# A change to a kernel

A Trainium2 kernel in raw Bass. Each change is traced through the code before it is run; then its result is given, and at the end why.

## The inputs

From the reference program:

~~~python
D_MODEL = 1024
BATCH = 1
SEQ = 256
DEPTH = 2
HEAD_DIM = 64
A_WIDTH = D_MODEL // 2
A_HEADS = A_WIDTH // HEAD_DIM
CHUNK = 128
B_WIDTH = D_MODEL // 2
CONV_WIDTH = 31
IN_WIDTH = 2 * A_WIDTH + 2 * B_WIDTH
ATTN_HEADS = D_MODEL // HEAD_DIM
DILATED_PATTERNS = ((128, 1), (512, 4), (2048, 16))
BLOCK = 128
ROPE_THETA = 10000.0
D_FF = 2816
FFN_CONV_WIDTH = 3
EPS = 1e-6
NEG = -1e30
DEPTH_2 = 1
N_BRANCH = 3
BRANCH_WIDTH = 512
SSM_HEADS = 8
SSM_HEAD_DIM = 64
SSM_INNER = 512
SSM_GROUPS = 2
SSM_STATE = 128
SSM_CONV = 4
SSD_CHUNK = 128
SSM_XBC = SSM_INNER + 2 * SSM_GROUPS * SSM_STATE
SB_HEADS = 4
SB_HEAD_DIM = 128
SB_INNER = 512
SB_BLOCK = 128
GDN_HEADS = 4
GDN_HEAD_DIM = 128
GDN_INNER = 512
GDN_CONV = 4
GDN_CHUNK = 64
MOE_GROUPS = 4
EXPERTS_PER_GROUP = 8
N_EXPERTS = 32
MOE_TOP_K = 2
EXPERT_FF = 512
MOE_BLOCK = 128
IN_SPLITS = (SSM_INNER, SSM_XBC, SSM_HEADS, 3 * SB_INNER, 3 * GDN_INNER, GDN_HEADS, GDN_HEADS, GDN_INNER, N_BRANCH * D_MODEL)
def setup_inputs(seed=0):
    out = dict(first_inputs(seed))
    for name, value in second_inputs(seed + 1).items():
        if name != "x":
            out[name + "_2"] = value
    return out
def setup_inputs(seed=0):
    import zlib
    import numpy as np
    out = dict(_drawn_inputs(seed))
    spreads = {}
    factors = {'even_b_in': 2.859,
     'even_v_ln_g': 6.631,
     'even_v_ln_b': 7.511,
     'even_b_s': 4.526,
     'even_conv_ln_g': 4.176,
     'even_conv_ln_b': 5.17,
     'odd_norm_g': 6.122,
     'ffn_norm_g': 2.906,
     'ffn_conv_b': 2.672,
     'norm_mix_2': 7.35,
     'norm_ffn_2': 6.083,
     'ssm_conv_b_2': 32.589,
     'ssm_d_2': 64.0,
     'ssm_norm_2': 29.573,
     'sb_q_norm_2': 8.0,
     'sb_k_norm_2': 8.0,
     'gdn_norm_2': 8.0,
     'b_group_2': 64.0,
     'b_router_2': 8.0}
    for name, (base, spread) in spreads.items():
        noise = np.random.default_rng([zlib.crc32(name.encode()), seed]).standard_normal(out[name].shape)
        drawn = base * np.exp(spread * noise) if base else spread * noise
        out[name] = jnp.asarray(drawn.astype(out[name].dtype))
    for name, factor in factors.items():
        out[name] = (out[name] * factor).astype(out[name].dtype)
    return out
~~~

## The kernel

This version passes the check below. Parts that the changes do not touch are left out, as marked.

~~~python
from contextlib import ExitStack
import numpy as np
import concourse.bass as bass
from concourse import mybir
F32 = mybir.dt.float32
F32R = mybir.dt.float32r
I32 = mybir.dt.int32
ALU = mybir.AluOpType
ACT = mybir.ActivationFunctionType
AX = mybir.AxisListType.X
ds = bass.ds
P = 128
T = 256
NT = T // P
D = 1024
KD = D // P
# ... lines 17 to 25 left out
RING = 4
ADA0 = 24
E = 32
EG = 4
# ... lines 30 to 35 stand in the diff
QKV1 = OUT0 + KD + 3 * KF
ADA1 = QKV1 + 3 * KD
OUT1 = ADA1 + 48 - ADA0
BLOCK2 = OUT1 + KD + 3 * KF
# ... lines 40 to 58 left out
def const_arrays():
# ... lines 60 to 78 left out
    out = {
        "eps": np.full((P, 1), EPS), "one": np.ones((P, 1)), "ones": np.ones((P, P)),
        "ident": j == t, "mean512": np.full((P, P), 1.0 / HALF),
# ... lines 82 to 87 left out
        "iota": np.tile(np.arange(P) % SLOTS, (P, 1)), "iota_e": np.tile(np.arange(E), (P, 1)),
# ... lines 89 to 103 left out
    def __call__(self, sem, k=1):
# ... lines 105 to 108 left out
class Arena:
    def __init__(self, tensor, size):
        self.t, self.at, self.size = tensor, 0, size
    def take(self, n):
        self.at += n
        assert self.at <= self.size, self.at
        return self.t[:, self.at - n:self.at]
def program(nc, A, out):
    cols, ncols = col_layout()
    consts = const_arrays()
    ctx = ExitStack()
    with ctx:
        def sb(name, shape, dt=F32):
            return ctx.enter_context(nc.sbuf_tensor(name, shape, dt))
        def sem(name):
            return ctx.enter_context(nc.semaphore(name))
        x = sb("x", [P, KD, T])
        h = sb("h", [P, KD, T])
        sq = sb("sq", [P, KD, T])
        rs = sb("rs", [P, 4, T])
        cat = sb("cat", [P, KD, T])
        ring = sb("ring", [P, RING, D])
        colp = sb("colp", [P, ncols])
        nconst = sum(v.shape[1] for v in consts.values())
        cst = sb("cst", [P, nconst])
        rows = sb("rows", [P, NROWS])
        mod = sb("mod", [P, 48])
# ... lines 136 to 141 stand in the diff
            K[name] = cst[:, at:at + v.shape[1]]
            at += v.shape[1]
        def col(name, i=0, n=1):
            a = cols[name][0] + i
# ... lines 146 to 149 left out
        with ExitStack() as first_block:
            def sb1(name, shape, dt=F32, stack=first_block):
                return stack.enter_context(nc.sbuf_tensor(name, shape, dt))
            w_hi, w_lo = sb1("w_hi", [P, RING, D], F32R), sb1("w_lo", [P, RING, D], F32R)
            r_hi, r_lo = sb1("r_hi", [P, KD, T], F32R), sb1("r_lo", [P, KD, T], F32R)
            with ExitStack() as mixers:
                MIXERS = 14016
                mixers_t = sb1("mixers", [P, MIXERS], stack=mixers)
# ... lines 158 to 164 stand in the diff
        consts_loaded = sem("consts_loaded")
        extra_loaded = sem("extra_loaded")
        panel_loaded = [sem(f"panel_loaded{b}") for b in range(RING)]
        panel_done = sem("panel_done")
# ... lines 169 to 206 left out
        mod_copied = sem("mod_copied")
        stored = sem("stored")
        events = {}
        def ev(name):
# ... lines 211 to 217 stand in the diff
            ap = (of or S2).take(n)
            names = "abcd"[:len(shape)]
            return ap if len(shape) == 1 else ap.rearrange(
                f"p ({' '.join(names)}) -> p {' '.join(names)}", **{k: s for k, s in zip(names[1:], shape[1:])})
        xb = buf(8, T)
        zs = buf(KH, T)
        gq = buf(12, T)
        gg = buf(KH, T)
        sq_kv = buf(12, T)
        ybr = buf(12, T)
        spin, spl, spe = buf(NT, 12), buf(NT, 12), buf(NT, 12)
        adt = buf(NT, 12)
        beta, beta_in, eg, beg, kdec = (buf(NT, 4) for _ in range(5))
        ea = buf(12)
        cums = buf(NT, 24)
        mdec, mdif, gdif = buf(NT, 8), buf(NT, 8), buf(NT, 4)
        qn = buf(1)
        g_kt, g_vt, g_er, g_kb, g_qd, g_dec, g_mt, g_at, g_d, g_dt, g_w, g_ml, g_r2 = (buf(4, T) for _ in range(13))
        g_s = buf(4, P)
        mark = S2.at
        m_xt, m_bt, m_xdd, m_g = buf(NT, HALF), buf(T), buf(HALF), buf(2, T)
        m_er, m_cd, m_h = buf(8, P), buf(8, P), buf(HALF)
        m_seg = cat
        S2.at = mark
        b_vt, b_l, b_lb, b_nk = buf(NT, HALF), buf(4, 3 * P), buf(4, 3 * P), buf(4, 3 * P)
        merged = cat
        BRANCHES = (0, 2, 1)
        gates8, gtmp = xb, zs[:, 0, :]
        gated = sem("gated")
# ... lines 247 to 269 stand in the diff
            def done(self, j=0, it=None, per=RING):
                self.eng.wait_ge(panel_done, self.n + j + 1 if it is None else it * per + (self.n + j + 1))
                return (self.n + j) % RING
# ... lines 273 to 286 left out
        def wait_split(eng, n, it=None):
# ... lines 288 to 291 left out
        a = Arena(mixers_t, MIXERS)
# ... lines 293 to 302 left out
        a = Arena(mixers_t, MIXERS)
# ... lines 304 to 307 left out
        vt1 = a.take(NT * D).rearrange("p (c f) -> p c f", c=NT)
# ... lines 309 to 314 left out
        r1 = a.take(2 * HEADS)
        block = ctx.enter_context(nc.Block())
        def statbank(n):
# ... lines 318 to 323 stand in the diff
        def _(sp):
            seen = Seen()
            n_panels = [0]
            panels_seen = Panels(sp)
            def load_panel(j=None, it=None, per=RING):
                n = n_panels[0] + (j or 0)
                slot = n % RING
# ... lines 331 to 336 left out
                if it is None:
                    src = A["panels"][n, :, :]
                else:
                    src = A["panels"][ds(it * per + n, 1), :, :].rearrange("o p k -> p (o k)")
                sp.dma_start(ring[:, slot, :], src).then_inc(panel_loaded[slot], 16)
# ... lines 342 to 346 left out
            def load_loop(count):
                with sp.Fori(0, count // RING) as it:
# ... lines 349 to 351 left out
            sp.dma_start(x[:, :, :], A["x"]).then_inc(consts_loaded, 16)
            early = 2 + P
            sp.dma_start(cst[:, 0:early], A["consts"][:, 0:early]).then_inc(consts_loaded, 16)
            sp.dma_start(colp[:, :], A["cols"]).then_inc(consts_loaded, 16)
            load_panels(4)
            sp.dma_start(cst[:, early:], A["consts"][:, early:]).then_inc(extra_loaded, 16)
            sp.dma_start(rows[:, :], A["rows"].partition_broadcast(P)).then_inc(extra_loaded, 16)
            sp.dma_start(ws0[:, :, :], A["even_w_s"]).then_inc(extra_loaded, 16)
            sp.dma_start(wsmall[:, :, :], A["w_small"]).then_inc(extra_loaded, 16)
# ... lines 361 to 382 left out
            def load_expert(e, s, before=None):
                if before is not None:
                    sp.wait_ge(M["C"], before)
                for part, dst in ((0, e_wg), (1, e_wu)):
                    sp.dma_start(dst[:, s, :, :].rearrange("p k f -> p (k f)"),
                                 A["experts"][e, part, :, :].rearrange("e p f -> p (e f)")).then_inc(M[f"gu_loaded{s}"], 16)
                if before is not None:
                    sp.wait_ge(M["E"], before)
                sp.dma_start(e_wd[:, s, :, :].rearrange("p k f -> p (k f)"),
                             A["experts"][e, 2, :, :].rearrange("e p f -> p (e f)")).then_inc(M[f"d_loaded{s}"], 16)
            for s in range(2):
                load_expert(slice(s, s + 1), s)
            with sp.Fori(1, E // 2) as it:
                for s in range(2):
                    load_expert(ds(it * 2 + s, 1), s, it * 2 + (s - 1))
            sp.wait_ge(M["flag"], 1)
            more = sp.value_load(flag_i[0:1, 0:1], min_val=0, max_val=1)
            with sp.If(more == 1):
                for p in range(1, PASSES):
                    with sp.Fori(0, E // 2) as it:
                        for s in range(2):
                            load_expert(ds(it * 2 + s, 1), s, it * 2 + (s - 1 + p * E))
            for half in range(2):
                sp.wait_ge(ev("x_out"), 4 * half + 4)
                sp.dma_start(out[:, 4 * half:4 * half + 4, :], x[:, 4 * half:4 * half + 4, :]).then_inc(stored, 16)
            sp.wait_ge(stored, 32)
        @block.tensor
        def _(pe):
# ... lines 411 to 417 left out
            def bank(b, it=None, per=1, later=0):
# ... lines 419 to 427 left out
            def split_matmul(o, w, r, start, stop):
                slot, c = w
                pe.matmul(o, w_hi[:, slot, c], r[0], start=start, stop=False, skip_group_check=True)
                pe.matmul(o, w_hi[:, slot, c], r[1], start=False, stop=False, skip_group_check=True)
                return pe.matmul(o, w_lo[:, slot, c], r[0], start=False, stop=stop, skip_group_check=True)
            def split_linear(b, first=False):
                for i in range(KD):
                    if first:
                        pe.wait_ge(h_ready, seen(h_ready))
                    mm = split_matmul(lin[b][:, 0:T], (b, slice(i * P, (i + 1) * P)), (r_hi[:, i, :], r_lo[:, i, :]),
# ... lines 438 to 446 left out
            def linear(rhs, count, k=KD, first=False):
                for m in range(count):
                    b = split_panel() if rhs is None else panel()
                    bank(b)
# ... lines 451 to 486 left out
            def ffn():
                for j in range(4):
                    b = split_panel(j)
                    bank(b)
                    split_linear(b, first=j == 0)
                with pe.Fori(1, KF // 2) as it:
# ... lines 493 to 649 left out
            def turned(dst, pairs, event):
                for i, s in enumerate(pairs):
                    mm = pe.transpose(dst[:, i * P:(i + 1) * P], s, K["ident"])
                mm.then_inc(event, 1)
# ... lines 654 to 712 left out
            for c in range(NT):
                turned(mixbank(c), [gq[:, 4 + j, c * P:(c + 1) * P] for j in range(4)], ev("g_kt_turned"))
            for c in range(NT):
                pe.wait_ge(ev("g_kt_copied"), c + 1)
                turned(mixbank(c), [gq[:, 8 + j, c * P:(c + 1) * P] for j in range(4)], ev("g_vt_turned"))
            spread(stat, lambda i, c: beta[:, c, i:i + 1], K["ident"]).then_inc(ev("g_beta_ready"), 1)
# ... lines 719 to 737 left out
            for i in range(4):
                for c in range(NT):
                    mm = pe.transpose(stat[:, i, c * P:(c + 1) * P], g_mt[:, i, c * P:(c + 1) * P], K["ident"])
# ... lines 741 to 743 left out
            blocks = [(i, slice(c * P, (c + 1) * P)) for i in range(4) for c in range(NT)]
# ... lines 745 to 772 left out
            for ch in range(4):
                c, o = ch // 2, 64 * (ch % 2)
                s = slice(ch * 64, ch * 64 + 64)
# ... lines 776 to 802 left out
            for c in range(NT):
                turned(mixbank(c), [sq_kv[:, 8 + j, c * P:(c + 1) * P] for j in range(4)], ev("b_vt_turned"))
# ... lines 805 to 807 left out
            def bbank(i):
                return mixbank(i) if i < 2 else statbank(i)
# ... lines 810 to 836 left out
            for c in range(NT):
                for i in range(KD):
                    if c == 0:
                        pe.wait_ge(h_ready, seen(h_ready))
                    mm = pe.matmul(mixbank(0)[:, c * 36:(c + 1) * 36], h[:, i, c * P:(c + 1) * P], wsmall[:, i, 16:52],
                                   start=i == 0, stop=i == KD - 1, skip_group_check=True)
            mm.then_inc(ev("logits_ready"), 1)
            panels.settled()
# ... lines 845 to 853 stand in the diff
            pe.matmul(mixbank(0)[:, E:2 * E], K["ones"], assign[:, 0, :], start=False, stop=True, skip_group_check=True)
            pe.matmul(mixbank(0)[:, 2 * E:3 * E], K["ones"], assign[:, 0, :], start=True, stop=False, skip_group_check=True)
# ... lines 856 to 871 stand in the diff
                        m = half * 4 + j
                        mm = pe.matmul(lin[m // 2][:, (m % 2) * T:(m % 2 + 1) * T], e_yb[64 * half:64 * half + 64, j * P:(j + 1) * P],
# ... lines 874 to 934 stand in the diff
        @block.scalar
        def _(act):
            seen = Seen()
            panels = Panels(act)
            def norm(src, tiles, groups=1, width=D):
# ... lines 940 to 942 left out
            def split_hi(upto):
                for n in range(next_split[0], upto):
                    next_split[0] = n + 1
                    if is_split(n):
                        act.wait_ge(panel_loaded[n % RING], 16 * (n // RING + 1))
                        act.wait_ge(panel_done, n - RING + 1)
                        act.activation(w_hi[:, n % RING, :], ring[:, n % RING, :], ACT.Copy).then_inc(w_hi_ready, 1)
            def split_hi_loop(n, it):
                act.wait_ge(panel_loaded[n % RING], it * 16 + 16 * (n // RING + 1))
                act.wait_ge(panel_done, it * RING + (n - RING + 1))
                act.activation(w_hi[:, n % RING, :], ring[:, n % RING, :], ACT.Copy).then_inc(w_hi_ready, 1)
            def stream_norm(first=False, down=False):
# ... lines 955 to 967 left out
                norm_rest(1, D)
# ... lines 969 to 976 left out
            def take(dst, func=ACT.Copy, **kw):
                b = panels.done()
                act.activation(dst, lin[b][:, 0:T], func, **kw).then_inc(bank_free[b], 1)
# ... lines 980 to 982 left out
            def tap0(dst, b, w, bias):
                act.activation(dst, lin[b][:, 0:T], ACT.Identity, bias=bias, scale=w).then_inc(tap0_done, 1)
            def ffn(l):
# ... lines 986 to 988 left out
                with act.Fori(0, KF // 2) as it:
                    for j in range(4):
# ... lines 991 to 994 left out
                        tap0(ub[:, j, :], b, colp[:, ds(it * 2 + (w2 + tile), 1)], colp[:, ds(it * 2 + (cb + tile), 1)])
# ... lines 996 to 1002 left out
                with act.Fori(0, 4) as it:
# ... lines 1004 to 1017 left out
            with act.Fori(0, ADA0 // 4) as it:
                for j in range(4):
                    b = panels.done(j, it)
                    act.activation(modraw[:, ds(it * 4 + j, 1), :].rearrange("p n c -> p (n c)"), lin[b][:, 0:32], ACT.Copy)\
# ... lines 1022 to 1029 left out
            for j in range(KH):
                act.activation(cat[:, KH + j, :], cv0[:, j, :], ACT.Silu, bias=col("cln_b", j)).then_inc(yb_ready, 1)
# ... lines 1032 to 1040 left out
            for i in range(HEADS + 2):
                if i < HEADS:
# ... lines 1043 to 1045 left out
                    for c, (a0, a1) in enumerate(((0, P), (P, 3 * P))):
# ... lines 1047 to 1049 left out
                if i < HEADS and i % 2 == 1:
                    g = i // 2
                    act.wait_ge(panel_done, panels.n + 3)
                    act.activation(modraw[:, 3 * g:3 * g + 3, :], lin[2 + g % 2][:, 0:96], ACT.Copy)\
                        .then_inc(mod_copied, 1)
                    panels.n += 3
                if i >= 2:
# ... lines 1057 to 1060 left out
                    act.activation(pt1[:, g % 4, :], statbank(g)[:, 0:SC], ACT.Copy).then_inc(pt_copied, 1)
# ... lines 1062 to 1069 left out
            def conv_tiles(dst, count, w, bias, done):
                for n in range(count + 1):
                    if n < count:
                        tap0(dst[:, n, :], panels.done(n), w(n), bias(n))
                    if n:
                        panels.taken(n - 1)
                        ins = act.activation(dst[:, n - 1, :], dst[:, n - 1, :], ACT.Silu)
# ... lines 1077 to 1082 left out
            norm_rest(1, D)
            def shifted(half):
                for k in range(KD):
                    act.wait_ge(ev("h_scaled"), half * KD + k + 1)
                    act.activation(h[:, k, :], h[:, k, :], ACT.Identity, bias=mod[:, 3 * half * KD + k:3 * half * KD + k + 1])\
# ... lines 1088 to 1140 left out
            for n in range(1, 6):
                act.wait_ge(ev("g_w_ready"), n)
                act.activation(g_w, mixp[:, :, :], ACT.Copy).then_inc(ev("g_w_copied"), 1)
                gates(0, 3 + n, 4 + n)
            act.wait_ge(ev("g_wt_ready"), 1)
            act.activation(g_w, mixp[:, :, :], ACT.Copy).then_inc(ev("g_wt_copied"), 1)
# ... lines 1147 to 1166 left out
            act.activation(b_l, b_lb, ACT.Exp).then_inc(ev("b_exp_ready"), 1)
            gates(2, 6, 12)
            gates(1, 0, 12)
            stream_norm()
# ... lines 1171 to 1200 stand in the diff
                first += (POOL_SLOT - first) % RING
                with pool.Fori(0, (end - first + RING - 1) // RING) as it:
                    pool.wait_ge(w_hi_ready, it * RING + (splits_before(first) + 1))
                    pool.tensor_tensor(w_lo[:, POOL_SLOT, :], ring[:, POOL_SLOT, :], w_hi[:, POOL_SLOT, :].bitcast(F32),
                                       ALU.subtract).then_inc(w_split_pool, 1)
        @block.vector
        def _(dve):
            seen = Seen()
            panels = Panels(dve)
            def link(ins):
                ins.then_inc(dve_step, 1)
                dve.wait_ge(dve_step, seen(dve_step))
# ... lines 1213 to 1218 left out
            def split_lo_loop(n, it=None):
# ... lines 1220 to 1223 left out
                dve.tensor_tensor(w_lo[:, n % RING, :], ring[:, n % RING, :], w_hi[:, n % RING, :].bitcast(F32), ALU.subtract)\
                    .then_inc(w_split, 1)
            def split_stream(gain):
                dve.wait_ge(rs_ready, seen(rs_ready))
                at = {}
                for k in range(KD + 2):
# ... lines 1230 to 1237 left out
                    if k >= 2:
                        dve.wait_ge(dve_step, at["hi", k - 2])
                        dve.tensor_tensor(r_lo[:, k - 2, :], h[:, k - 2, :], r_hi[:, k - 2, :].bitcast(F32), ALU.subtract)\
                            .then_inc(h_ready, 1)
            def split_rows(tiles, src):
                link(dve.tensor_copy(r_hi[:, tiles, :], src))
                return dve.tensor_tensor(r_lo[:, tiles, :], src, r_hi[:, tiles, :].bitcast(F32), ALU.subtract)
# ... lines 1245 to 1259 left out
            def ffn(l):
# ... lines 1261 to 1266 left out
                def hidden(t, it, i):
                    return t[:, ds(it * 2 + i, 1), :].rearrange("p k t -> p (k t)")
# ... lines 1269 to 1271 left out
                def hidden_lo(it, i, step):
                    dve.wait_ge(dve_step, it * 8 + step)
                    dve.tensor_tensor(hidden(hid_lo, it, i), sgf[:, i, :], hidden(hid_hi, it, i).bitcast(F32), ALU.subtract)\
                        .then_inc(act_tile, 1)
                with dve.Fori(0, KF // 2) as it:
                    step = base
                    for j in range(4):
# ... lines 1279 to 1281 left out
                        dve.scalar_tensor_tensor(ub[:, j, 1:T], lin[b][:, 0:T - 1], colp[:, ds(it * 2 + (tile + 2 * KF), 1)],
# ... lines 1283 to 1290 left out
                        dve.scalar_tensor_tensor(ub[:, j, 2:T], lin[b][:, 0:T - 2], colp[:, ds(it * 2 + tile, 1)],
# ... lines 1292 to 1306 left out
                with dve.Fori(0, 4) as it:
# ... lines 1308 to 1316 left out
            def centre(src, n):
                dve.wait_ge(mean_ready, n + 1)
                dve.tensor_tensor(xc0, src, mixp[:, 2 * n:2 * n + 1, :].broadcast_to([P, KH, T]), ALU.subtract)\
                    .then_inc(centred, 1)
                dve.wait_ge(centred, n + 1)
            def modulations(first):
                link(dve.tensor_tensor(modraw, modraw, K["diag32"].unsqueeze(1).broadcast_to([P, 24, 32]), ALU.mult))
                link(dve.tensor_reduce(mod[:, first:first + 24], modraw, AX, ALU.add))
                link(dve.tensor_tensor(mod[:, first:first + 24], mod[:, first:first + 24], col("b_ada", first, 24), ALU.add))
            for half in range(2):
                dve.memset(hc0[:, 2 * half:2 * half + 2, 0:PADC], 0.0).then_inc(act_tile, 1)
# ... lines 1328 to 1342 left out
            with dve.Fori(1, CONV) as tap:
                for j in range(KH):
                    dve.wait_ge(conv_step, tap * KH + (j - 3))
                    dve.scalar_tensor_tensor(cv0[:, j, :], hc0[:, j, ds(tap, T)], colp[:, ds(tap * KH + (cols["conv_w"][0] + j), 1)],
                                             cv0[:, j, :], ALU.mult, ALU.add).then_inc(conv_step, 1)
            dve.wait_ge(extra_loaded, 64)
            link(dve.tensor_tensor(wsm0, ws0, K["upto"].unsqueeze(1).broadcast_to([P, 8, P]), ALU.mult))
# ... lines 1350 to 1364 left out
            for half in range(2):
                for c in range(NT):
                    o = 64 * half
# ... lines 1368 to 1370 left out
            dve.tensor_tensor(cat[:, 0:KH, :], xc0, u0, ALU.mult).then_inc(ya_ready, 1)
            dve.wait_ge(ya_ready, 1)
            split_rows(slice(0, KH), cat[:, 0:KH, :]).then_inc(r_split, 1)
# ... lines 1374 to 1379 left out
            for j in range(KH):
                dve.wait_ge(yb_ready, j + 1)
                split_rows(slice(KH + j, KH + j + 1), cat[:, KH + j:KH + j + 1, :]).then_inc(r_split, 1)
# ... lines 1383 to 1479 left out
            dve.tensor_tensor(gdif, cums[:, :, 12:16], cums[:, :, 8:12], ALU.subtract).then_inc(ev("cums_copied"), 1)
# ... lines 1481 to 1505 left out
            for c in range(NT):
                dve.wait_ge(ev("m_xt_turned"), c + 1)
                dve.tensor_tensor(m_xt[:, c, :].rearrange("p (h d) -> p h d", d=HD), mixbank(c).rearrange("p (h d) -> p h d", d=HD),
                                  spl[:, c, 0:8].unsqueeze(2).broadcast_to([P, 8, HD]), ALU.mult).then_inc(ev("m_xt_copied"), 1)
            dve.wait_ge(ev("m_g_ready"), 1)
            link(dve.tensor_copy(m_bt, statbank(0)[:, 0:T]))
            dve.tensor_copy(m_g, statbank(1).rearrange("p (g t) -> p g t", g=2)).then_inc(ev("m_g_copied"), 1)
            dve.wait_ge(ev("m_xt_copied"), 1)
            dve.tensor_tensor(m_xdd.rearrange("p (h d) -> p h d", d=HD), m_xt[:, 0, :].rearrange("p (h d) -> p h d", d=HD),
                              mdec[:, 0, :].unsqueeze(2).broadcast_to([P, 8, HD]), ALU.mult).then_inc(ev("m_xdd_ready"), 1)
# ... lines 1516 to 1529 left out
            for k in range(2):
                ins = dve.tensor_tensor(m_cd[:, 4 * k:4 * k + 4, :], m_er[:, 4 * k:4 * k + 4, :],
                                        xb[:, 6 + k:7 + k, P:T].broadcast_to([P, 4, P]), ALU.mult)
# ... lines 1533 to 1537 left out
            for k in range(2):
                seg = m_seg[:, 4 * k:4 * k + 4, :]
                ins = dve.tensor_tensor(seg, seg, m_g[:, k:k + 1, :].broadcast_to([P, 4, T]), ALU.mult)
# ... lines 1541 to 1556 left out
            def per_head(ap):
                return ap.unsqueeze(2).broadcast_to([P, 4, P])
            def tokens(buf, c):
                return buf[:, 2 * c:2 * c + 2, :].rearrange("p a t -> p (a t)").rearrange("p (h d) -> p h d", h=4)
# ... lines 1561 to 1581 left out
            def masks(name):
                return K[name].unsqueeze(1).broadcast_to([P, 8, P])
# ... lines 1584 to 1592 left out
            link(dve.tensor_tensor(flat(g_dt), masks("ident"), flat(g_dt), ALU.subtract))
# ... lines 1594 to 1596 left out
            dve.tensor_tensor(flat(g_d), masks("ident"), flat(g_d), ALU.subtract).then_inc(ev("g_d_ready"), 1)
            dve.wait_ge(ev("g_d_ready"), 1)
            gate_branch(0, 0)
            for n in range(1, 6):
# ... lines 1601 to 1603 left out
                if n < 5:
                    link(dve.tensor_tensor(flat(g_ml), flat(g_mt), masks(f"lowT{n + 1}"), ALU.mult))
                    dve.wait_ge(ev("g_dd_ready"), n)
                    link(dve.tensor_tensor(g_dt, g_dt, stat[:, :, :], ALU.subtract))
                    dve.tensor_tensor(g_d, g_d, mixp[:, :, :], ALU.subtract).then_inc(ev("g_d_ready"), 1)
                    dve.wait_ge(ev("g_d_ready"), n + 1)
                else:
                    dve.tensor_tensor(g_dt, g_dt, stat[:, :, :], ALU.subtract).then_inc(ev("g_dt_final"), 1)
# ... lines 1612 to 1615 left out
            for ch in range(4):
                c, o = ch // 2, 64 * (ch % 2)
                vn, u = g_ml[o:o + 64, :, c * P:(c + 1) * P], g_kb[o:o + 64, :, c * P:(c + 1) * P]
                if ch:
                    dve.wait_ge(ev("g_ws_ready"), ch)
                    dve.tensor_tensor(vn, u, mixbank(0)[o:o + 64, :].rearrange("p (h d) -> p h d", h=4), ALU.subtract)\
# ... lines 1622 to 1656 left out
            for k in range(2):
                s = slice(2 * k, 2 * k + 2)
                dve.scalar_tensor_tensor(b_lb[:, s, :], zbanks(k), 0.0, b_l[:, s, :], ALU.min, ALU.subtract)
                ins = dve.scalar_tensor_tensor(b_nk[:, s, :], zbanks(k), 0.0, b_l[:, s, :], ALU.max, ALU.add)
            link(ins)
            before = K["before"].unsqueeze(1).broadcast_to([P, 4, P])
# ... lines 1663 to 1666 left out
            for k in range(2):
                s = slice(2 * k, 2 * k + 2)
                ins = dve.tensor_tensor(b_lb[:, s, :], b_lb[:, s, :], zbanks(k), ALU.subtract)
# ... lines 1670 to 1682 left out
            dve.memset(e_dT, 0.0).then_inc(M["dT"], 1)
            dve.memset(e_yb, 0.0).then_inc(M["yb"], 1)
            dve.memset(e_sg, 0.0).then_inc(M["hid"], 1)
            dve.memset(rankp, -1.0)
            dve.memset(wp, 0.0)
            dve.wait_ge(ev("logits_ready"), 1)
            a0 = ROWS["b_route"][0]
            link(dve.tensor_tensor(r_lg, mixbank(0)[:, 0:72].rearrange("p (c n) -> p c n", c=NT),
                                   rows[:, a0:a0 + 36].unsqueeze(1).broadcast_to([P, NT, 36]), ALU.add))
            def wide(ap, n):
                return ap.unsqueeze(2).broadcast_to([P, NT, n])
            def iota(n):
                return K["iota_e"][:, 0:n].unsqueeze(1).broadcast_to([P, NT, n])
            def first_max(onehot, values, best, n):
                link(dve.tensor_reduce(best, values, AX, ALU.max))
                link(dve.tensor_tensor(onehot, values, wide(best, n), ALU.is_equal))
                link(dve.scalar_tensor_tensor(onehot, onehot, -1000.0, iota(n), ALU.mult, ALU.add))
# ... lines 1700 to 1708 stand in the diff
                mask = r_goh[:, c, :].unsqueeze(2).broadcast_to([P, EG, E // EG])
                link(dve.tensor_tensor(dst, v, mask, ALU.mult))
            link(dve.tensor_scalar(r_goh, r_goh, -1.0, -NEG, ALU.add, ALU.mult))
            for c in range(NT):
                dst = r_ml[:, c, :].rearrange("p (g e) -> p g e", g=EG)
                mask = r_goh[:, c, :].unsqueeze(2).broadcast_to([P, EG, E // EG])
                link(dve.tensor_tensor(dst, dst, mask, ALU.add))
            first_max(r_oh1, r_ml, r_m1, E)
            link(dve.scalar_tensor_tensor(r_ml, r_oh1, NEG, r_ml, ALU.mult, ALU.add))
# ... lines 1718 to 1723 stand in the diff
            link(dve.scalar_tensor_tensor(r_rank, ranks, 1.0, assign, ALU.add, ALU.mult))
            link(dve.tensor_scalar(r_rank, r_rank, -1.0, None, ALU.add))
# ... lines 1726 to 1743 stand in the diff
            dve.wait_ge(ev("top_exp"), 1)
            link(dve.tensor_scalar(r_w1, r_e2, 1.0, None, ALU.add))
            link(dve.reciprocal(r_w1, r_w1))
            link(dve.tensor_tensor(r_w1, r_w1, r_pg, ALU.mult))
            link(dve.tensor_tensor(r_w2, r_w1, r_e2, ALU.mult))
            link(dve.tensor_tensor(r_oh1, r_oh1, wide(r_w1, E), ALU.mult))
            link(dve.tensor_tensor(r_oh2, r_oh2, wide(r_w2, E), ALU.mult))
# ... lines 1751 to 1782 stand in the diff
                                         mod[:, 5 * KD + m:5 * KD + m + 1], x[:, m, :], ALU.mult, ALU.add)\
                    .then_inc(ev("x_out"), 1)
def kernel(**inputs):
# ... lines 1786 to 1801 left out
    def columns(w):
        n = w.shape[1] // P
        return w.reshape(KD, P, n, P).transpose(2, 1, 0, 3).reshape(n, P, D)
    def ffn(l):
        up = columns(g["ffn_w_up"][l]).reshape(2, KF, P, D).transpose(1, 0, 2, 3).reshape(2 * KF, P, D)
        return [up, g["ffn_w_down"][l].reshape(KF, P, D)]
# ... lines 1808 to 1810 left out
    stream = [_np.stack(order, axis=1).reshape(8, P, D), even[4:8], even[0:4], ada[0:ADA0], columns(g["even_w_out"][0])]
# ... lines 1812 to 1814 left out
    for i in (0, 2, 1):
        branch = g["w_branch_2"][0][i].reshape(KH, P, 4, T).transpose(2, 1, 0, 3).reshape(4, 1, P, D)
        pairs = gates[i * KD:(i + 1) * KD].reshape(4, 2, P, D)
        stream.append(_np.concatenate([branch, pairs], axis=1).reshape(12, P, D))
    stream.append(columns(g["w_out_2"][0]))
    panels = _np.ascontiguousarray(_np.concatenate(stream, axis=0))
    experts = _np.ascontiguousarray(_np.stack([
        g["w_gate_2"][0].reshape(E, KD, P, HALF).transpose(0, 2, 1, 3).reshape(E, P, KD * HALF),
        g["w_up_2"][0].reshape(E, KD, P, HALF).transpose(0, 2, 1, 3).reshape(E, P, KD * HALF),
        g["w_down_2"][0].reshape(E, KH, P, D).transpose(0, 2, 1, 3).reshape(E, P, KH * D)], axis=1))
# ... lines 1825 to 1844 left out
    return y.transpose(2, 1, 0).reshape(1, T, D)
~~~

## The check

Each version is built for the chip and then run in the instruction-level simulator with its race detector on. The run must end, and the outputs must be finite and agree with the reference within bounds. A version can fail by a data race, a semaphore race, a deadlock, NaN or inf, wrong values, a read of memory that it has not written, or a refusal by the build. The simulator fills memory that was never written with NaN and refuses most reads of bytes that still belong to an earlier tile.

## Change 1, to the kernel above

~~~diff
--- before.py
+++ after.py
@@ -30,6 +30,7 @@
 SLOTS = 64
 PASSES = T // SLOTS
 NE = E * PASSES
+QUAD = 4
 Z0, XBC0, DT0, SB0, GQ0, GAB0, GG0, BR0 = 0, 512, 1536, 1544, 3080, 4616, 4624, 5136
 LN_PANELS = 16
 OUT0 = LN_PANELS + ADA0
@@ -136,6 +137,8 @@
         gains = sb("gains", [P, 2 * KD])
         modraw = sb("modraw", [P, 24, 32])[:, :, :]
         c_act = sb("c_act", [P, KD])
+        wsmall = sb("wsmall", [P, KD, 52])
+        flag_i = sb("flag_i", [P, 1], I32)[:, :]
         ARENA = 33008
         K, at = {}, 0
         for name, v in consts.items():
@@ -158,7 +161,13 @@
             hid_hi, hid_lo = sb1("hid_hi", [P, KF, T], F32R), sb1("hid_lo", [P, KF, T], F32R)
             ub = sb1("ub", [P, 4, T])
             sgf = sb1("sgf", [P, 2, T])
-        arena_t = sb("arena", [P, ARENA])
+        with ExitStack() as second_block:
+            arena_t = sb1("arena", [P, ARENA], stack=second_block)
+        MOE = 27648
+        assert MOE + 2 * NT * D + 2 * NT * QUAD * SLOTS <= ARENA
+        moe_t = sb("moe_arena", [P, MOE])
+        h_tm_hi, h_tm_lo = sb("h_tm_hi", [P, NT, D], F32R), sb("h_tm_lo", [P, NT, D], F32R)
+        e_sel = sb("e_sel", [P, 2, NT, QUAD * SLOTS], F32R)
         lin = [ctx.enter_context(nc.psum_tensor(f"lin{b}", [P, 512], F32)) for b in range(4)]
         stat = ctx.enter_context(nc.psum_tensor("stat", [P, 4, T], F32))
         mixp = ctx.enter_context(nc.psum_tensor("mixp", [P, 4, T], F32))
@@ -211,7 +220,6 @@
             if name not in events:
                 events[name] = sem(name)
             return events[name]
-        wsmall = sb("wsmall", [P, KD, 52])
         S2 = Arena(arena_t, ARENA)
         def buf(*shape, of=None):
             n = int(np.prod(shape))
@@ -247,23 +255,21 @@
         def zbanks(k):
             ps = (mixp, stat)[k][:, :, :].rearrange("p (b a) t -> p b (a t)", b=2)
             return ps[:, :, 0:3 * P]
-        a = Arena(arena_t, ARENA)
+        a = Arena(moe_t, MOE)
         e_wg, e_wu = buf(2, KD, HALF, of=a), buf(2, KD, HALF, of=a)
         e_wd = buf(2, KH, D, of=a)
-        h_tm = buf(NT, D, of=a)
-        e_sel, e_selw = buf(2, NT, SLOTS, of=a), buf(2, NT, P, of=a)
-        e_hg, e_hgT_flat, e_sg, e_hid, e_yb = buf(512, of=a), buf(512, of=a), buf(T, of=a), buf(T, of=a), buf(512, of=a)
-        e_hgT = e_hgT_flat.rearrange("p (j h s) -> p j h s", j=4, h=2)
+        e_selw = buf(2, NT, P, of=a)
+        e_sg, e_hid, e_yb = buf(T, of=a), buf(T, of=a), buf(512, of=a)
+        e_hgT = (cat, h)
         e_dT = buf(512, of=a)
         e_hidT = e_dT[:, 0:T].rearrange("p (j h s) -> p j h s", j=2, h=2)
-        rankp, wp = buf(NT, NE + 2, of=a), buf(NT, NE + 2, of=a)
+        rankp, wp = buf(NT, NE + 2 * QUAD, of=a), buf(NT, NE + 2 * QUAD, of=a)
         r_lg, r_ml, r_oh1, r_oh2, assign, r_rank = (buf(NT, n, of=a) for n in (36, E, E, E, E, E))
         r_goh, r_ge = buf(NT, EG, of=a), buf(NT, EG, of=a)
         r_best, r_at, r_m1, r_m2, r_e2, r_pg, r_w1, r_w2 = (buf(NT, of=a) for _ in range(8))
         r_cnt = buf(1, of=a)
-        flag_i = ctx.enter_context(nc.sbuf_tensor("flag_i", [P, 1], I32))[:, :]
-        M = {n: sem(f"moe_{n}") for n in ("gu_loaded0", "gu_loaded1", "d_loaded0", "d_loaded1", "sel", "selw", "hg", "hgT",
-                                          "silu", "hid", "dT", "yb", "A", "B", "C", "D", "E", "F", "y", "flag")}
+        M = {n: sem(f"moe_{n}") for n in ("gu_loaded0", "gu_loaded1", "d_loaded0", "d_loaded1", "sel", "selw", "hgT",
+                                          "silu", "hid", "dT", "yb", "A", "C", "D", "E", "F", "y", "flag")}
         class Panels:
             def __init__(self, eng):
                 self.eng, self.n, self.free = eng, 0, [0] * 4
@@ -318,6 +324,8 @@
             return stat[:, 2 * (n % 2):2 * (n % 2) + 2, :].rearrange("p a t -> p (a t)")
         def mixbank(n):
             return mixp[:, 2 * (n % 2):2 * (n % 2) + 2, :].rearrange("p a t -> p (a t)")
+        def turn_bank(g):
+            return statbank(g - 1) if g in (1, 2) else mixbank(1)
         def downbank(n):
             return statbank(n) if n < 2 else mixbank(n)
         @block.sync
@@ -845,9 +853,9 @@
             pe.wait_ge(M["dT"], 1)
             for g in range(4):
                 pe.matmul(lin[g][:, :], e_dT[:, 0:P], cst[:, 0:512], start=True, stop=False, skip_group_check=True)
-                if g:
-                    pe.wait_ge(ev("ht_copied"), g)
-                turned(mixbank(1), [h[:, (g % 2) * 4 + j, (g // 2) * P:(g // 2 + 1) * P] for j in range(4)], ev("ht_turned"))
+                if g == 3:
+                    pe.wait_ge(ev("ht_copied"), 1)
+                turned(turn_bank(g), [h[:, (g % 2) * 4 + j, (g // 2) * P:(g // 2 + 1) * P] for j in range(4)], ev("ht_turned"))
             pe.wait_ge(ev("assigned"), 1)
             pe.matmul(mixbank(0)[:, 0:E], K["before"], assign[:, 0, :], start=True, stop=True, skip_group_check=True)
             pe.matmul(mixbank(0)[:, E:2 * E], K["before"], assign[:, 1, :], start=True, stop=False, skip_group_check=True)
@@ -856,16 +864,14 @@
             pe.matmul(mixbank(0)[:, 2 * E:3 * E], K["ones"], assign[:, 1, :], start=False, stop=True, skip_group_check=True)\
                 .then_inc(ev("ranks_ready"), 1)
             pe.wait_ge(ev("ht_copied"), 4)
-            def moe_gather(s):
-                for c in range(NT):
-                    for half in range(2):
-                        mm = pe.matmul(statbank(0)[64 * half:64 * half + 64, :], e_sel[:, s, c, :],
-                                       h_tm[:, c, half * 512:(half + 1) * 512], start=c == 0, stop=c == 1, skip_group_check=True)
+            def moe_gather(quad, part, bank):
+                for j in range(2):
+                    k = slice((2 * part + j) * P, (2 * part + j + 1) * P)
+                    for c in range(NT):
+                        for n, t in enumerate((h_tm_hi, h_tm_lo)):
+                            mm = pe.matmul(bank[:, j * T:(j + 1) * T], t[:, c, k], e_sel[:, quad % 2, c, :],
+                                           start=c == 0 and n == 0, stop=c == 1 and n == 1, skip_group_check=True)
                 mm.then_inc(M["A"], 1)
-            def moe_turn():
-                for j in range(4):
-                    mm = pe.transpose(statbank(1)[:, j * P:(j + 1) * P], e_hg[:, j * P:(j + 1) * P], K["ident"])
-                mm.then_inc(M["B"], 1)
             def moe_combine():
                 for j in range(4):
                     for half in range(2):
@@ -874,61 +880,60 @@
                                        e_dT[64 * half:64 * half + 64, T:2 * T], start=False, stop=False, skip_group_check=True)
                 return mm
             pe.wait_ge(M["sel"], 1)
-            moe_gather(0)
-            pe.wait_ge(M["hg"], 1)
-            moe_turn()
-            pe.wait_ge(M["sel"], 2)
-            moe_gather(1)
+            for part in range(4):
+                if part >= 2:
+                    pe.wait_ge(M["hgT"], part - 1)
+                moe_gather(0, part, statbank(part))
+            pe.wait_ge(M["flag"], 1)
             def moe_step(it, s):
-                pe.wait_ge(M[f"gu_loaded{s}"], it * 32 + 32)
-                pe.wait_ge(M["hgT"], it * 2 + (s + 1))
-                pe.wait_ge(M["hid"], it * 2 + (s + 1))
+                quad, slot = s // QUAD, s % 2
+                pe.wait_ge(M[f"gu_loaded{slot}"], it * 128 + (s // 2 + 1) * 32)
+                pe.wait_ge(M["hgT"], it * 8 + (4 * quad + 4))
+                pe.wait_ge(M["hid"], it * 8 + (s + 1))
                 for k in range(KD):
-                    lhs = e_hgT[:, k % 4, k // 4, :]
+                    lhs = e_hgT[quad][:, k, s % QUAD * SLOTS:(s % QUAD + 1) * SLOTS]
                     for half in range(2):
                         o = mixbank(0)[64 * half:64 * half + 64, :]
-                        pe.matmul(o[:, 0:T], lhs, e_wg[:, s, k, half * T:(half + 1) * T], start=k == 0, stop=k == KD - 1,
+                        pe.matmul(o[:, 0:T], lhs, e_wg[:, slot, k, half * T:(half + 1) * T], start=k == 0, stop=k == KD - 1,
                                   skip_group_check=True)
                     for half in range(2):
                         o = mixbank(0)[64 * half:64 * half + 64, :]
-                        mm = pe.matmul(o[:, T:2 * T], lhs, e_wu[:, s, k, half * T:(half + 1) * T], start=False,
+                        mm = pe.matmul(o[:, T:2 * T], lhs, e_wu[:, slot, k, half * T:(half + 1) * T], start=False,
                                        stop=k == KD - 1, skip_group_check=True)
                 mm.then_inc(M["C"], 1)
-                pe.wait_ge(M["yb"], it * 2 + (s + 1))
-                pe.wait_ge(M["dT"], it * 2 + (s + 1))
+                pe.wait_ge(M["yb"], it * 8 + (s + 1))
+                pe.wait_ge(M["dT"], it * 8 + (s + 1))
                 moe_combine().then_inc(M["F"], 1)
-                pe.wait_ge(M["hg"], it * 2 + (s + 2))
-                moe_turn()
-                pe.wait_ge(M["hid"], it * 2 + (s + 2))
-                pe.wait_ge(M["selw"], it * 2 + (s + 1))
+                pe.wait_ge(M["hid"], it * 8 + (s + 2))
+                pe.wait_ge(M["selw"], it * 8 + (s + 1))
                 for j in range(2):
                     pe.transpose(mixbank(1)[:, j * P:(j + 1) * P], e_hid[:, j * P:(j + 1) * P], K["ident"])
                 for c in range(NT):
-                    mm = pe.transpose(mixbank(1)[:, T + c * P:T + (c + 1) * P], e_selw[:, s, c, :], K["ident"])
+                    mm = pe.transpose(mixbank(1)[:, T + c * P:T + (c + 1) * P], e_selw[:, slot, c, :], K["ident"])
                 mm.then_inc(M["D"], 1)
-                pe.wait_ge(M["sel"], it * 2 + (s + 3))
-                moe_gather(s)
-                pe.wait_ge(M[f"d_loaded{s}"], it * 16 + 16)
-                pe.wait_ge(M["dT"], it * 2 + (s + 2))
-                pe.wait_ge(M["hgT"], it * 2 + (s + 2))
+                pe.wait_ge(M["sel"], it * 2 + (quad + 2))
+                pe.wait_ge(M["hgT"], it * 8 + (s + 4))
+                moe_gather(quad + 1, s % QUAD, statbank(0))
+                pe.wait_ge(M[f"d_loaded{slot}"], it * 64 + (s // 2 + 1) * 16)
+                pe.wait_ge(M["dT"], it * 8 + (s + 2))
                 for k in range(4):
                     for half in range(2):
                         mm = pe.matmul(statbank(1)[64 * half:64 * half + 64, :], e_hidT[:, k % 2, k // 2, :],
-                                       e_wd[:, s, k, half * 512:(half + 1) * 512], start=k == 0, stop=k == 3, skip_group_check=True)
+                                       e_wd[:, slot, k, half * 512:(half + 1) * 512], start=k == 0, stop=k == 3, skip_group_check=True)
                 mm.then_inc(M["E"], 1)
             def moe_last(e):
                 pe.wait_ge(M["yb"], e + 2)
                 pe.wait_ge(M["dT"], e + 2)
                 moe_combine().then_inc(M["y"], 1)
-            with pe.Fori(0, E // 2) as it:
-                moe_step(it, 0)
-                moe_step(it, 1)
+            with pe.Fori(0, E // 8) as it:
+                for s in range(8):
+                    moe_step(it, s)
             pe.wait_ge(M["flag"], 1)
             more = pe.value_load(flag_i[0:1, 0:1], min_val=0, max_val=1)
             with pe.If(more == 1):
-                with pe.Fori(E // 2, NE // 2) as it:
-                    moe_step(it, 0)
-                    moe_step(it, 1)
+                with pe.Fori(E // 8, NE // 8) as it:
+                    for s in range(8):
+                        moe_step(it, s)
                 moe_last(NE - 1)
             with pe.Else():
                 moe_last(E - 1)
@@ -1171,30 +1176,34 @@
             shifted(1)
             for g in range(4):
                 act.wait_ge(ev("ht_turned"), g + 1)
-                act.activation(h_tm[:, g // 2, (g % 2) * 512:(g % 2 + 1) * 512], mixbank(1), ACT.Copy).then_inc(ev("ht_copied"), 1)
+                act.activation(h_tm_hi[:, g // 2, (g % 2) * 512:(g % 2 + 1) * 512], turn_bank(g), ACT.Copy).then_inc(ev("ht_hi"), 1)
             act.wait_ge(ev("route_in"), 1)
             act.activation(r_ge, r_ge, ACT.Exp).then_inc(ev("group_exp"), 1)
             act.wait_ge(ev("top_in"), 1)
             act.activation(r_e2, r_e2, ACT.Exp).then_inc(ev("top_exp"), 1)
-            act.wait_ge(M["B"], 1)
-            act.activation(e_hgT_flat, statbank(1), ACT.Copy).then_inc(M["hgT"], 1)
+            def turned_tokens(quad, part, bank):
+                act.activation(e_hgT[quad % 2][:, 2 * part:2 * part + 2, :].rearrange("p k t -> p (k t)"), bank, ACT.Copy)\
+                    .then_inc(M["hgT"], 1)
+            for part in range(4):
+                act.wait_ge(M["A"], part + 1)
+                turned_tokens(0, part, statbank(part))
             def moe_step(it, s):
-                act.wait_ge(M["C"], it * 2 + (s + 1))
-                act.wait_ge(M["hid"], it * 2 + (s + 1))
+                act.wait_ge(M["C"], it * 8 + (s + 1))
+                act.wait_ge(M["hid"], it * 8 + (s + 1))
                 act.activation(e_sg, mixbank(0)[:, 0:T], ACT.Silu).then_inc(M["silu"], 1)
-                act.wait_ge(M["B"], it * 2 + (s + 2))
-                act.activation(e_hgT_flat, statbank(1), ACT.Copy).then_inc(M["hgT"], 1)
-                act.wait_ge(M["E"], it * 2 + (s + 1))
+                act.wait_ge(M["A"], it * 8 + (s + 5))
+                turned_tokens(s // QUAD + 1, s % QUAD, statbank(0))
+                act.wait_ge(M["E"], it * 8 + (s + 1))
                 act.activation(e_yb, statbank(1), ACT.Copy).then_inc(M["yb"], 1)
-            with act.Fori(0, E // 2) as it:
-                moe_step(it, 0)
-                moe_step(it, 1)
+            with act.Fori(0, E // 8) as it:
+                for s in range(8):
+                    moe_step(it, s)
             act.wait_ge(M["flag"], 1)
             more = act.value_load(flag_i[0:1, 0:1], min_val=0, max_val=1)
             with act.If(more == 1):
-                with act.Fori(E // 2, NE // 2) as it:
-                    moe_step(it, 0)
-                    moe_step(it, 1)
+                with act.Fori(E // 8, NE // 8) as it:
+                    for s in range(8):
+                        moe_step(it, s)
         @block.gpsimd
         def _(pool):
             for first, end in ((OUT0, ADA1), (OUT1, BLOCK2)):
@@ -1700,9 +1709,16 @@
                 link(dve.tensor_reduce(r_at, onehot, AX, ALU.min))
                 link(dve.tensor_scalar(r_at, r_at, 1000.0, None, ALU.add))
                 link(dve.tensor_tensor(onehot, iota(n), wide(r_at, n), ALU.is_equal))
+            def lower_tokens(g):
+                dve.wait_ge(ev("ht_hi"), g + 1)
+                c, d = g // 2, slice((g % 2) * 512, (g % 2 + 1) * 512)
+                dve.tensor_tensor(h_tm_lo[:, c, d], turn_bank(g), h_tm_hi[:, c, d].bitcast(F32), ALU.subtract)\
+                    .then_inc(ev("ht_copied"), 1)
             groups, experts = r_lg[:, :, 0:EG], r_lg[:, :, EG:EG + E]
             first_max(r_goh, groups, r_best, EG)
             dve.tensor_tensor(r_ge, groups, wide(r_best, EG), ALU.subtract).then_inc(ev("route_in"), 1)
+            for g in range(3):
+                lower_tokens(g)
             for c in range(NT):
                 v = experts[:, c, :].rearrange("p (g e) -> p g e", g=EG)
                 dst = r_ml[:, c, :].rearrange("p (g e) -> p g e", g=EG)
@@ -1718,6 +1734,7 @@
             first_max(r_oh2, r_ml, r_m2, E)
             dve.tensor_tensor(r_e2, r_m2, r_m1, ALU.subtract).then_inc(ev("top_in"), 1)
             dve.tensor_tensor(assign, r_oh1, r_oh2, ALU.add).then_inc(ev("assigned"), 1)
+            lower_tokens(3)
             dve.wait_ge(ev("assigned"), 1)
             dve.wait_ge(ev("ranks_ready"), 1)
             ranks = mixbank(0)[:, 0:2 * E].rearrange("p (c n) -> p c n", c=NT)
@@ -1726,18 +1743,19 @@
             for p in range(PASSES):
                 ins = dve.tensor_scalar(rankp[:, :, p * E:(p + 1) * E], r_rank, -float(p * SLOTS), None, ALU.add)
             link(ins)
-            def select(dst, e):
+            def select(quad, e):
                 for c in range(NT):
-                    ins = dve.tensor_scalar(dst[:, c, :], K["iota"][:, 0:SLOTS], rankp[:, c, e], None, ALU.is_equal)
+                    ins = dve.tensor_tensor(e_sel[:, quad % 2, c, :].rearrange("p (e s) -> p e s", e=QUAD),
+                                            K["iota"][:, 0:SLOTS].unsqueeze(1).broadcast_to([P, QUAD, SLOTS]),
+                                            rankp[:, c, e].unsqueeze(2).broadcast_to([P, QUAD, SLOTS]), ALU.is_equal)
                 ins.then_inc(M["sel"], 1)
             def weigh(dst, e):
                 for c in range(NT):
                     ins = dve.tensor_scalar(dst[:, c, :], K["iota"], rankp[:, c, e], wp[:, c, e], ALU.is_equal, ALU.mult)
                 ins.then_inc(M["selw"], 1)
-            def gathered():
-                dve.tensor_copy(e_hg, statbank(0)).then_inc(M["hg"], 1)
-            select(e_sel[:, 0, :, :], slice(0, 1))
-            select(e_sel[:, 1, :, :], slice(1, 2))
+            select(0, slice(0, QUAD))
+            link(dve.tensor_reduce(r_cnt, mixbank(0)[:, 2 * E:3 * E], AX, ALU.max))
+            dve.tensor_scalar(flag_i, r_cnt, float(SLOTS), None, ALU.is_gt).then_inc(M["flag"], 1)
             dve.wait_ge(ev("group_exp"), 1)
             link(dve.tensor_reduce(r_pg, r_ge, AX, ALU.add))
             link(dve.reciprocal(r_pg, r_pg))
@@ -1751,32 +1769,25 @@
             for p in range(PASSES):
                 ins = dve.tensor_tensor(wp[:, :, p * E:(p + 1) * E], r_oh1, r_oh2, ALU.add)
             link(ins)
-            link(dve.tensor_reduce(r_cnt, mixbank(0)[:, 2 * E:3 * E], AX, ALU.max))
-            dve.tensor_scalar(flag_i, r_cnt, float(SLOTS), None, ALU.is_gt).then_inc(M["flag"], 1)
             weigh(e_selw[:, 0, :, :], slice(0, 1))
-            dve.wait_ge(M["A"], 1)
-            gathered()
-            dve.wait_ge(M["A"], 2)
-            dve.wait_ge(M["B"], 1)
-            gathered()
+            select(1, slice(QUAD, 2 * QUAD))
             def moe_step(it, s):
-                dve.wait_ge(M["A"], it * 2 + (s + 1))
-                select(e_sel[:, s, :, :], ds(it * 2 + (s + 2), 1))
-                dve.wait_ge(M["silu"], it * 2 + (s + 1))
+                if s % QUAD == 0:
+                    dve.wait_ge(M["A"], it * 8 + (s + 4))
+                    select(s // QUAD, ds(it * 8 + (s + 2 * QUAD), QUAD))
+                dve.wait_ge(M["silu"], it * 8 + (s + 1))
                 dve.tensor_tensor(e_hid, e_sg, mixbank(0)[:, T:2 * T], ALU.mult).then_inc(M["hid"], 1)
-                dve.wait_ge(M["D"], it * 2 + (s + 1))
+                dve.wait_ge(M["D"], it * 8 + (s + 1))
                 dve.tensor_copy(e_dT, mixbank(1)).then_inc(M["dT"], 1)
-                weigh(e_selw[:, 1 - s, :, :], ds(it * 2 + (s + 1), 1))
-                dve.wait_ge(M["A"], it * 2 + (s + 3))
-                gathered()
-            with dve.Fori(0, E // 2) as it:
-                moe_step(it, 0)
-                moe_step(it, 1)
+                weigh(e_selw[:, 1 - s % 2, :, :], ds(it * 8 + (s + 1), 1))
+            with dve.Fori(0, E // 8) as it:
+                for s in range(8):
+                    moe_step(it, s)
             more = dve.value_load(flag_i[0:1, 0:1], min_val=0, max_val=1)
             with dve.If(more == 1):
-                with dve.Fori(E // 2, NE // 2) as it:
-                    moe_step(it, 0)
-                    moe_step(it, 1)
+                with dve.Fori(E // 8, NE // 8) as it:
+                    for s in range(8):
+                        moe_step(it, s)
             dve.wait_ge(M["y"], 1)
             for m in range(KD):
                 dve.scalar_tensor_tensor(x[:, m, :], lin[m // 2][:, (m % 2) * T:(m % 2 + 1) * T],
~~~

### Trace

1. Hunks in order.
 - QUAD = 4.
 - `wsmall`, `flag_i` allocated earlier.
 - `arena` goes on a stack that closes; `moe_arena`, `h_tm_hi/lo`, `e_sel` (F32R) are laid over its bytes.
 - MoE buffers reshuffled; `e_hgT = (cat, h)`; semaphores "hg", "B" go.
 - `turn_bank`: transposes spread over mixbank(1), statbank(0), statbank(1), mixbank(1).
 - PE: gather by quads of experts, straight into transposed form; loops of 8 steps.
 - ACT: hi halves of the tokens, copies to `e_hgT`.
 - DVE: lo halves, four-expert `select`, flag computed earlier, loops of 8.

2. Space. MOE takes: 3×8192 = 24576; e_selw 512 → 25088; e_sg, e_hid, e_yb → 26112; e_dT → 26624; rankp, wp 2×272 → 27168; 72+5×64 → 27560; 16 → 27576; 16 → 27592; r_cnt → 27593 ≤ 27648. Then 27648 + 4096 + 1024 = 32768 ≤ 33008 words, so the overlay stays inside the former arena. `wsmall` and `flag_i` only move. First block: 49152 bytes of w/r plus 56064 of mixers = 105216, below the arena's 132032. The peak does not grow.

3. Who still uses the overlaid bytes? Old layout: g_w starts at 23789, g_ml 24813, g_r2 25837, g_s 26861–27373, b_vt 27373, b_l 28397, b_lb 29933, b_nk 31469–33005. The DVE memsets (e_dT, e_yb, e_sg, rankp, wp) hit the g_ range; `h_tm_*` and `e_sel` hit the b_ range. These mixers feed the branch merge and output projection, whose results DVE consumes before its memsets; PE matmuls complete in program order by the Trainium skill's TensorE page. ACT writes `h_tm_hi` after `shifted(1)`, which waits on DVE's `h_scaled`. Expert DMA targets keep words 0..24576 as before. The merge lines are partly left out; nothing printed contradicts this order.

4. Token turning. PE g=0,1,2 write three separate banks; g=3 reuses mixbank(1) after `pe.wait_ge(ev("ht_copied"), 1)`. ht_copied is now incremented only by DVE in `lower_tokens`, which waits `ht_hi` ≥ g+1, after ACT's read. So PE g=3 follows both readers, and ACT and DVE never read one bank together. Is there a cycle? DVE does `lower_tokens(0..2)` after route_in, needing ht_hi 3; ACT needs ht_turned 3; PE gives these without a wait. ACT's fourth copy needs PE g=3, which needs ht_copied 1. DVE issues `assigned` before `lower_tokens(3)`. No cycle. For stat's earlier readers: the norm's statistics precede h, and PE waited on `h_ready` for the logits.

5. DVE subtract legality: `turn_bank(g)` is the one PSUM input, [P,512]; the SBUF input is the bitcast hi; output F32R in SBUF. The same hi/lo form is used for `w_lo`. The PSUM page allows at most one PSUM tensor input; satisfied.

6. Gather arithmetic. `t[:, c, k]` is [128 tokens,128 features], the moving operand `e_sel[:, quad % 2, c, :]` [128,256]; output [128,256] at `bank[:, j*T:(j+1)*T]`, half a bank. Both operands are F32R. Each j group is four matmuls, start only on the first. The j=1 start clears the bank's bits after j=0 finished, leaving its data. Part p, j gives feature chunk 2p+j, and ACT writes chunks 2p, 2p+1 of `e_hgT`. The consumer reads `[:, k, s%4*64 ...]`: 64 slots of its expert, with weight chunk k. Token columns (g%2)*512 match h chunks (g%2)*4+j. Values agree, with hi+lo restoring precision.

7. `select`: rankp slice [P,4] becomes [P,4,64] by broadcast; iota [P,64] is broadcast over four; e_sel is viewed "p e s". Order matches the slot slice. Largest dynamic index: it=15, s=4: 120+4+8 = 132..136; rankp's width is 128+8 = 136, and DVE sets its tail to −1. `weigh` reaches 128.

8. sel counts: two before the loop, then 2it+3 at s=0 and 2it+4 at s=4. PE needs `it*2 + (quad + 2)`: it=0 quad 0: 2; quad 1: 3, selected at DVE step 0. it=3 quad 1: 9, given at step (3,0). e_sel[0] is rewritten after A ≥ 8it+4, when the four gathers of quad 2it are done; e_sel[1] at s=4 after A ≥ 8it+8, when steps 0–3 have gathered. Both WARs close.

9. hgT and A: four initially, then one per step. Initial parts 2, 3 wait hgT 1, 2 before reusing statbank(0), (1). Step (0,0) needs hgT 4; step (0,4) needs 8 = 4+4; (1,0) needs 12. In-loop gather waits `it*8 + (s + 4)`, which covers the previous copy out of statbank(0). ACT waits A ≥ 8it+s+5, this step's gather. Can ACT overwrite `e_hgT` still being read? At steps 4–7 it writes cat, last read by steps 0–3; at steps 0–3 it writes h, last read by the preceding steps 4–7 (at first by the transposes). The A increment sits on a later PE matmul, so those reads are complete.

10. Removed waits. The old wait on hgT before the down matmul guarded statbank(1), which now holds only the down result inside the loop. Its reader is ACT's e_yb copy, and PE waits `yb` ≥ 8it+s+1 earlier in the step. On the first step the initial part-3 copy is covered by hgT ≥ 4.

11. Flag move: DVE reads `mixbank(0)[:, 2*E:3*E]` before issuing flag; PE's new `pe.wait_ge(M["flag"], 1)` comes before step 0 writes mixbank(0). The earlier ranks read is linked. DVE's own `value_load` comes after silu waits, which follow PE's flag wait. DVE reaches flag without needing PE's gather, so there is no cycle.

12. DMA counts: per eight experts each slot gets four: 4×32 = 128 and 4×16 = 64, matching `it*128 + (s // 2 + 1) * 32` and `it*64 + ...*16`. The second loop starts at E//8 = 4, expert 32, following on. SP's C and E waits count experts as before, and slot = s%2.

13. Remaining counts. hid, dT, yb start at 1 and rise once a step; waits s+1 and s+2 fit. selw starts at 1; `e_selw[1 - s % 2]` is rewritten after D ≥ s+1, which covers its previous reader. e_hid and mixbank(1) are held by D and dT. At step 4 DVE waits A 8it+8, which PE gives in step 3, before C of step 4. After the last step moe_last waits e+2: reached. No stuck wait.

14. Weighing. No fault found. The riskiest access is ACT's write of `e_hgT` into cat and h while PE still uses them; `act.wait_ge(M["A"], it * 8 + (s + 5))` closes it. Residual doubt lies in the overlay against left-out mixer lines and in builder handling of the dynamic four-wide slice. The forecast is a pass.

Verdict before the run: it passes the check (chance of passing: 86 in 100).

### Result

The version passed the check. It also gave the right result on a Trainium2 chip.

## Why change 1 passed

A near version read memory that it had not written, or went out of bounds:

~~~text
RuntimeError: Attempt to read data for sbuf tensor wsmall (id: 33) accessed memory that's potentially conflicting with
  - arena (line 153, 
~~~

From that version to this one:

~~~diff
--- before.py
+++ after.py
@@ -138,4 +138,6 @@
         modraw = sb("modraw", [P, 24, 32])[:, :, :]
         c_act = sb("c_act", [P, KD])
+        wsmall = sb("wsmall", [P, KD, 52])
+        flag_i = sb("flag_i", [P, 1], I32)[:, :]
         ARENA = 33008
         K, at = {}, 0
@@ -163,4 +165,5 @@
             arena_t = sb1("arena", [P, ARENA], stack=second_block)
         MOE = 27648
+        assert MOE + 2 * NT * D + 2 * NT * QUAD * SLOTS <= ARENA
         moe_t = sb("moe_arena", [P, MOE])
         h_tm_hi, h_tm_lo = sb("h_tm_hi", [P, NT, D], F32R), sb("h_tm_lo", [P, NT, D], F32R)
@@ -218,5 +221,4 @@
                 events[name] = sem(name)
             return events[name]
-        wsmall = sb("wsmall", [P, KD, 52])
         S2 = Arena(arena_t, ARENA)
         def buf(*shape, of=None):
@@ -267,5 +269,4 @@
         r_best, r_at, r_m1, r_m2, r_e2, r_pg, r_w1, r_w2 = (buf(NT, of=a) for _ in range(8))
         r_cnt = buf(1, of=a)
-        flag_i = ctx.enter_context(nc.sbuf_tensor("flag_i", [P, 1], I32))[:, :]
         M = {n: sem(f"moe_{n}") for n in ("gu_loaded0", "gu_loaded1", "d_loaded0", "d_loaded1", "sel", "selw", "hgT",
                                           "silu", "hid", "dT", "yb", "A", "C", "D", "E", "F", "y", "flag")}
@@ -884,4 +885,5 @@
                     pe.wait_ge(M["hgT"], part - 1)
                 moe_gather(0, part, statbank(part))
+            pe.wait_ge(M["flag"], 1)
             def moe_step(it, s):
                 quad, slot = s // QUAD, s % 2
@@ -1753,4 +1755,6 @@
                 ins.then_inc(M["selw"], 1)
             select(0, slice(0, QUAD))
+            link(dve.tensor_reduce(r_cnt, mixbank(0)[:, 2 * E:3 * E], AX, ALU.max))
+            dve.tensor_scalar(flag_i, r_cnt, float(SLOTS), None, ALU.is_gt).then_inc(M["flag"], 1)
             dve.wait_ge(ev("group_exp"), 1)
             link(dve.tensor_reduce(r_pg, r_ge, AX, ALU.add))
@@ -1766,6 +1770,4 @@
                 ins = dve.tensor_tensor(wp[:, :, p * E:(p + 1) * E], r_oh1, r_oh2, ALU.add)
             link(ins)
-            link(dve.tensor_reduce(r_cnt, mixbank(0)[:, 2 * E:3 * E], AX, ALU.max))
-            dve.tensor_scalar(flag_i, r_cnt, float(SLOTS), None, ALU.is_gt).then_inc(M["flag"], 1)
             weigh(e_selw[:, 0, :, :], slice(0, 1))
             select(1, slice(QUAD, 2 * QUAD))
~~~

The place most easily broken is `wsmall`. `arena` now sits on `second_block`, whose `with` closes before `moe_t`, `h_tm_hi`, `h_tm_lo` and `e_sel` are allocated, yet `S2 = Arena(arena_t, ARENA)` goes on using those bytes. The overlays take 27648 + 4096 + 1024 = 32768 words of 33008, leaving 240. `wsmall` needs 8 × 52 = 416 words.

Allocated after them, as in the near version, it likely starts at word 32768 and takes those 240 words plus 176 beyond. `b_nk` covers words 31469 to 33005, so 237 of them lie under `wsmall`. SP loads `wsmall` early; `h[:, i, c * P:(c + 1) * P], wsmall[:, i, 16:52]` reads it after the mixers. The message names this pair, `wsmall` against `arena`; which read stopped it is not printed.

The line `wsmall = sb("wsmall", [P, KD, 52])` beside `c_act`, ahead of `arena`, keeps it apart. In the original kernel it came later, but `arena` was never released. The deciding rule, a tensor live alongside `arena` must not be allocated from its released bytes, comes from the code and the message. The overlays are written after the mixers' last use of those bytes; some of the ordering lines are left out, so this rests on the pass. The same diff also moves the flag reduction earlier and adds `pe.wait_ge(M["flag"], 1)`, which orders DVE's read of `mixbank(0)` before step 0 writes it; the message does not concern those lines. The passing version also gave the right result on the chip; the near version there: not run.

The trace in hindsight. Step 2 summed the overlay correctly, 32768 of 33008 words, and step 3 placed `b_nk` correctly at 31469 to 33005, but "`wsmall` and `flag_i` only move" passed over why the move matters: allocated after the overlays, `wsmall` falls on released `arena` bytes that `b_nk` still uses. That risk was not closed by a reason. Steps 8, 9 and 11 hold on recount: sel 9 at the last quad, `A` reaching 8it+8 in step 3, flag before step 0 writes mixbank(0). Step 3 rested on left-out merge lines; the pass settles its overlay order in the simulator, and the four-wide dynamic slice of step 14 was accepted by the build.

To carry over. When a tensor's scope is closed early so that later tensors reuse its bytes, list every later allocation, and check that any one live during the old tensor's use takes none of the bytes that the old tensor still uses, for instance by being made before it.
